# A change to a kernel

A Trainium2 kernel in Tile for eight cores. Each change is traced through the code before it is run; then its result is given, and at the end why.

## The inputs

From the reference program:

~~~python
D_MODEL = 2048
BATCH = 1
SEQ = 256
DEPTH = 1
CHUNK = 64
D_PLE = 256
FOX_HEAD_DIM = 64
FOX_WIDTH = D_MODEL // 2
FOX_HEADS = FOX_WIDTH // FOX_HEAD_DIM
Q_BLOCK = 128
SSD_HEAD_DIM = 64
SSD_WIDTH = D_MODEL // 2
SSD_HEADS = SSD_WIDTH // SSD_HEAD_DIM
SSD_GROUPS = 2
SSD_STATE = 128
SSD_CONV = 4
SSD_CONV_DIM = SSD_WIDTH + 2 * SSD_GROUPS * SSD_STATE
MIX_WIDTH = FOX_WIDTH + SSD_WIDTH
IN_SPLITS = [
    FOX_WIDTH,
    FOX_WIDTH,
    FOX_WIDTH,
    FOX_HEADS,
    SSD_WIDTH,
    SSD_GROUPS * SSD_STATE,
    SSD_GROUPS * SSD_STATE,
    SSD_WIDTH,
    SSD_HEADS,
]
IN_COLS = int(sum(IN_SPLITS))
D_FF = 5632
FFN_CONV = 3
EPS = 1e-6
kernel_name = "hybrid_fox_ssd_convffn_ple"
_drawn_inputs = setup_float32
def setup_float32(seed: int = 0) -> dict:
    key = jax.random.key(0)
    ks = jax.random.split(key, 24)
    f32 = jnp.float32
    def nrm(k, shape, scale):
        return jax.random.normal(k, shape, f32) * scale
    def gain(k, shape):
        return 1.0 + 0.05 * jax.random.normal(k, shape, f32)
    dt0 = jnp.exp(jax.random.uniform(ks[8], (DEPTH, SSD_HEADS), f32,
                                     np.log(1e-3).astype(np.float32), np.log(1e-1).astype(np.float32)))
    dt_bias = dt0 + jnp.log(-jnp.expm1(-dt0))
    return {
        "x": jax.random.normal(ks[0], (BATCH, SEQ, D_MODEL), f32),
        "p": jax.random.normal(ks[1], (DEPTH, BATCH, SEQ, D_PLE), f32),
        "mix_norm_w": gain(ks[2], (DEPTH, D_MODEL)),
        "w_in": nrm(ks[3], (DEPTH, D_MODEL, IN_COLS), D_MODEL ** -0.5),
        "fox_forget_bias": jax.random.uniform(ks[4], (DEPTH, FOX_HEADS), f32, 1.0, 4.0),
        "ssd_conv_w": nrm(ks[5], (DEPTH, SSD_CONV, SSD_CONV_DIM), SSD_CONV ** -0.5),
        "ssd_conv_b": nrm(ks[6], (DEPTH, SSD_CONV_DIM), 0.02),
        "ssd_dt_bias": dt_bias,
        "ssd_A_log": jnp.log(jax.random.uniform(ks[7], (DEPTH, SSD_HEADS), f32, 1.0, 16.0)),
        "ssd_D": gain(ks[9], (DEPTH, SSD_HEADS)),
        "ssd_norm_w": gain(ks[10], (DEPTH, SSD_WIDTH)),
        "w_out": nrm(ks[11], (DEPTH, MIX_WIDTH, D_MODEL), MIX_WIDTH ** -0.5),
        "ffn_norm_w": gain(ks[12], (DEPTH, D_MODEL)),
        "w_gate_up": nrm(ks[13], (DEPTH, D_MODEL, 2 * D_FF), D_MODEL ** -0.5),
        "ffn_conv_w": nrm(ks[14], (DEPTH, FFN_CONV, D_FF), FFN_CONV ** -0.5),
        "ffn_conv_b": nrm(ks[15], (DEPTH, D_FF), 0.02),
        "w_down": nrm(ks[16], (DEPTH, D_FF, D_MODEL), D_FF ** -0.5),
        "ple_norm_w": gain(ks[17], (DEPTH, D_MODEL)),
        "w_ple_gate": nrm(ks[18], (DEPTH, D_MODEL, D_MODEL), D_MODEL ** -0.5),
        "w_ple_proj": nrm(ks[19], (DEPTH, D_PLE, D_MODEL), D_PLE ** -0.5),
        "final_norm_w": gain(ks[20], (D_MODEL,)),
    }
def setup_float32(seed=0):
    import zlib
    import numpy as np
    out = dict(_drawn_inputs(seed))
    spreads = {}
    factors = {'ssd_conv_b': 3.428, 'ffn_conv_b': 6.964, 'ple_norm_w': 8.0}
    for name, (base, spread) in spreads.items():
        noise = np.random.default_rng([zlib.crc32(name.encode()), seed]).standard_normal(out[name].shape)
        drawn = base * np.exp(spread * noise) if base else spread * noise
        out[name] = __import__('jax').numpy.asarray(drawn.astype(out[name].dtype))
    for name, factor in factors.items():
        out[name] = (out[name] * factor).astype(out[name].dtype)
    return out
def setup_inputs():
    return {k: jnp.asarray(v).astype(jnp.bfloat16) for k, v in setup_float32(0).items()}
~~~

## The kernel

This version passes the check below. Parts that the changes do not touch are left out, as marked.

~~~python
from contextlib import ExitStack
from concourse import mybir
import concourse.bass as bass
ALU = mybir.AluOpType
AF = mybir.ActivationFunctionType
AX = mybir.AxisListType
AXES = ("core_a", "core_b", "hbm")
EPS = 1e-6
NEG = -1e30
DEPTH = 5
CS = (0, 128, 384)
def input_shard_spec():
    return {
        "fox_forget_bias": (None, AXES),
        "ssd_dt_bias": (None, AXES),
        "ssd_A_log": (None, AXES),
        "ssd_D": (None, AXES),
# ... lines 18 to 20 left out
        "ffn_conv_w": (None, None, AXES),
        "ffn_conv_b": (None, AXES),
# ... lines 23 to 34 left out
def kernel(tc, ins, outs):
    nc = tc.nc
    bf = mybir.dt.bfloat16
    f32 = mybir.dt.float32
    out = outs[0]
# ... lines 40 to 45 stand in the diff
            tc.psum_pool(name="mm", bufs=5) as PM, tc.psum_pool(name="mx", bufs=3) as PX, ExitStack() as es:
        ee = ExitStack()
        E = ee.enter_context(tc.sbuf_pool(name="early", bufs=1))
        win = ins["w_in"][0].rearrange("(k p) c -> p k c", p=128)
# ... lines 50 to 58 stand in the diff
            G.affine_select(out=c[:], in_=c[:], pattern=pattern, compare_op=op, fill=fill, base=0,
                            channel_multiplier=cm)
            return c
        idb = const("idb", bf, 0.0, 1.0, [[-1, 128]], 1, ALU.not_equal)
# ... lines 63 to 67 left out
        cbz = W.tile([128, 512], bf, name="cbz")
        V.memset(cbz[:], 0.0)
        on_h = W.tile([128, 128], bf, name="on_h")
        V.memset(on_h[:], 0.5)
        hp = W.tile([128, 4, 2], bf, name="hp")
        cvr = E.tile([4, 512], bf, name="cvr")
        pr2 = W.tile([5, 128], bf, name="pr2")
        G.dma_start(out=pr2[4:5, :], in_=ins["ssd_norm_w"][0:1, :])
        G.dma_start(out=pr2[0:2, :], in_=ins["ffn_norm_w"][0].rearrange("(a b) -> a b", b=128))
        G.dma_start(out=pr2[2:4, :], in_=ins["ple_norm_w"][0].rearrange("(a b) -> a b", b=128))
# ... lines 78 to 110 stand in the diff
            if len(chain) >= DEPTH:
                tc.add_manual_dep(d.ins, chain[-DEPTH].ins.name,
                                  mybir.DependencyInfo(mybir.DependencyClass.Sync, mybir.DependencyReason.DATA), reason="prefetch depth")
            chain.append(d)
        wo = W.tile([128, 16, 256], bf, name="wo")
        wov = ins["w_out"][0].rearrange("(k p) c -> p k c", p=128)
# ... lines 117 to 119 left out
        wguv = ins["w_gate_up"][0].rearrange("(k p) c -> p k c", p=128)
        for a, b in ((0, 384), (384, 704)):
            for g in range(2):
                for c in range(0, 16, 2):
                    wload(wgu[:, c:c + 2, g, a:b], wguv[:, c:c + 2, bass.ds(pid * 704 + (g * 5632 + a), b - a)])
        wd = W.tile([128, 8, 6, 256], bf, name="wd")
        V.memset(wd[64:128, :, 5, :], 0.0)
        wdv = ins["w_down"][0].rearrange("(r q) c -> r q c", q=704)
# ... lines 128 to 132 left out
        wload(pt[:], ins["p"][0, 0].rearrange("(t p) d -> p t d", p=128))
        wpp = W.tile([128, 2, 256], bf, name="wpp")
        wload(wpp[:], ins["w_ple_proj"][0].rearrange("(k p) c -> p k c", p=128))
        fnb = W.tile([128, 256], bf, name="fnb")
        wload(fnb[:], ins["final_norm_w"][:].partition_broadcast(128))
# ... lines 138 to 142 left out
        V.memset(onf[:], 1.0)
        oc2 = W.tile([128, 1], bf, name="oc2")
        V.memset(oc2[:], 1.0 / 2048)
        oc4 = W.tile([128, 1], bf, name="oc4")
# ... lines 147 to 153 stand in the diff
        es.enter_context(tc.manual_schedule(engines={mybir.EngineType.PE, mybir.EngineType.DVE, mybir.EngineType.Activation,
                                             mybir.EngineType.Pool}))
        def warm(n):
            ps = PM.tile([128, 512], f32, name="pm")
            for i in range(n):
# ... lines 159 to 168 stand in the diff
        rsb = W.tile([128, 2, 128], f32, name="rsb")
        junk = E.tile([128, 2048], bf, name="junk")
        def xprep(t):
            tsl = slice(t * 128, t * 128 + 128)
            for g in range(4):
                ps = PM.tile([128, 4, 128], bf, name="pm")
                for k in range(4):
                    kk = 4 * g + k
                    T.transpose(ps[:, k, :], xt[:, t, kk * 128:(kk + 1) * 128], idb[:])
                V.tensor_tensor(out=hT[:, 4 * g:4 * g + 4, tsl], in0=ps[:],
                                in1=mixw[:, 4 * g:4 * g + 4].unsqueeze(2).to_broadcast([128, 4, 128]), op=ALU.mult)
            S.activation(junk[:], xt[:, t, :], AF.Square, accum_out=ssq[:, t:t + 1])
            V.tensor_scalar(ssq[:, t:t + 1], ssq[:, t:t + 1], 1.0 / 2048, EPS, ALU.mult, ALU.add)
            G.tensor_tensor(out=rsc[:, t:t + 1], in0=ssq[:, t:t + 1], in1=mhalf[:], op=ALU.pow)
        def xstat(t):
            ps = PX.tile([128, 128], f32, name="px")
            T.matmul(ps[:], rsc[:, t:t + 1].to_broadcast([128, 128]), idf[:], start=True, stop=True)
            S.copy(rsb[:, t, :], ps[:])
        def rs(t, n):
            return rsb[:, t, :].unsqueeze(1).to_broadcast([128, n, 128])
        z4 = W.tile([128, 2, 4], f32, name="z4")
        sp = W.tile([128, 2, 4], f32, name="sp")
        e4 = W.tile([128, 2, 4], f32, name="e4")
# ... lines 192 to 205 stand in the diff
            S.activation(Ah[:], hp[:, 2, :], AF.Exp)
            S.activation(e4[:], e4[:], AF.Ln, bias=1.0)
        def gates_b():
            V.scalar_tensor_tensor(sp[:], z4[:], 0.0, e4[:], ALU.max, ALU.add)
# ... lines 210 to 222 stand in the diff
            V.tensor_copy(cvc[:], ps[:])
            for i in range(3):
                for k in range(4):
                    V.tensor_scalar(cdg[:, i, k, :], idb[:], cvc[:, i, k:k + 1], 0.5, ALU.mult, ALU.mult)
# ... lines 227 to 266 stand in the diff
        def bcol(ap):
            return ap.to_broadcast([128, 128])
        pes = {}
        def fox_a(t, hook=None):
            nk = t + 1
            sc = PX.tile([128, 2, 256], f32, name="px")
            for h in range(2):
                if h and hook:
                    hook()
                T.matmul(sc[:, h, 0:128 * nk], qT[:, h, t * 128:t * 128 + 128], kT[:, 0:128 * nk], start=True, stop=False)
# ... lines 277 to 280 left out
                T.matmul(sc[:, h, t * 128:t * 128 + 128], idb[:], mkq[:], start=False, stop=True)
            nm = K2.tile([128, 2], f32, name="nm")
            V.tensor_reduce(nm[:], sc[:, :, 0:128 * nk], AX.X, ALU.max, negate=True)
            pe = K2.tile([128, 2, 256], bf, name="pe")
            sm = K2.tile([128, 2], f32, name="sm")
            for h in range(2):
                S.activation(pe[:, h, 0:128 * nk], sc[:, h, 0:128 * nk], AF.Exp, bias=nm[:, h:h + 1],
                             accum_out=sm[:, h:h + 1])
            V.reciprocal(sm[:], sm[:])
            for h in range(2):
                V.tensor_scalar(pe[:, h, 0:128 * nk], pe[:, h, 0:128 * nk], sm[:, h:h + 1], None, ALU.mult)
            pes[t] = pe
        def fox_t(t):
            nk, pe = t + 1, pes[t]
            pT = PX.tile([128, 2, 2, 128], bf, name="px")
            for h in range(2):
                for b in range(nk):
                    T.transpose(pT[:, h, b, :], pe[:, h, b * 128:(b + 1) * 128], idb[:])
            pes[t] = pT
        def fox_v(t):
            nk, pT = t + 1, pes[t]
            pTs = K1.tile([128, 2, 2, 128], bf, name="pTs")
            V.tensor_copy(pTs[:, :, 0:nk, :], pT[:, :, 0:nk, :])
            yp = PX.tile([128, 128], f32, name="px")
            for h in range(2):
                for b in range(nk):
                    T.matmul(yp[:], vn[:, b, 64 * h:64 * h + 128], pTs[:, h, b, :], start=(h == 0 and b == 0),
                             stop=(h == 1 and b == nk - 1))
            S.copy(pay[t][:, 0:128], yp[:])
        def conv(t):
            tsl = slice(t * 128, t * 128 + 128)
            cv = PX.tile([128, 3, 128], f32, name="px")
            for i in range(3):
                for k in range(4):
                    T.matmul(cv[:, i, :], cdg[:, i, k, :], uc[:, i, t * 128 + k:t * 128 + k + 128], start=(k == 0), stop=False)
                T.matmul(cv[:, i, :], cbz[:, CS[i]:CS[i] + 128], on_h[:], start=False, stop=True)
            th = K2.tile([128, 3, 128], f32, name="th")
            S.activation(th[:], cv[:], AF.Tanh)
            V.scalar_tensor_tensor(xbc[:, :, tsl], th[:], 1.0, cv[:], ALU.add, ALU.mult)
        sst = ({}, {})
        def decay(t):
            ab = PX.tile([128, 4, 128], f32, name="px")
            for h in range(2):
                T.matmul(ab[:, h, :], bcol(dA[:, t, h:h + 1]), tri[:], start=True, stop=False)
                T.matmul(ab[:, h, :], idb[:], mkl[:], start=False, stop=True)
                if t == 1:
                    T.matmul(ab[:, 2 + h, :], bcol(dA[:, t, h:h + 1]), tri[:], start=True, stop=True)
            cl = PX.tile([128, 2, 2], f32, name="px")
            T.matmul(cl[:, 0, :], tri[:], dA[:, t, :], start=True, stop=True)
            if t == 1:
                T.matmul(cl[:, 1, :], sgt[:], dA[:, 0, :], start=True, stop=True)
            na = K2.tile([128, 2, 2], f32, name="na")
            V.tensor_scalar(na[:, 0, :], cl[:, 0, :], -1.0, None, ALU.mult)
            if t == 1:
                V.tensor_copy(na[:, 1, :], cl[:, 1, :])
            de = K1.tile([128, 4, 128], f32, name="de")
            for h in range(2):
                S.activation(de[:, h, :], ab[:, h, :], AF.Exp, bias=na[:, 0, h:h + 1])
                if t == 1:
                    S.activation(de[:, 2 + h, :], ab[:, 2 + h, :], AF.Exp, bias=na[:, 1, h:h + 1])
            sst[t]['de'] = de
# ... lines 342 to 349 stand in the diff
            de = sst[t]['de']
            gp = PX.tile([128, 2, 128], f32, name="px")
            T.matmul(gp[:, 0, :], xbc[:, 1, tsl], xbc[:, 2, tsl], start=True, stop=True)
            if t == 1:
                T.matmul(gp[:, 1, :], xbc[:, 1, 0:128], xbc[:, 2, tsl], start=True, stop=True)
# ... lines 355 to 361 stand in the diff
                    V.scalar_tensor_tensor(wm[:, 2 + h, :], de[:, 2 + h, :], sp[:, 0, 2 + h:3 + h], gp[:, 1, :],
                                           ALU.mult, ALU.mult)
            sst[t]['wm'] = wm
        def ssd_b(t):
            tsl = slice(t * 128, t * 128 + 128)
            tz, wm = sst[t]['tz'], sst[t]['wm']
            yp = PX.tile([128, 128], f32, name="px")
            T.matmul(yp[:], ddg[:], xbc[:, 0, tsl], start=True, stop=False)
            for h in range(2):
                hs = slice(64 * h, 64 * h + 128)
                if t == 1:
# ... lines 373 to 379 stand in the diff
            sst[t]['sq'] = sq
        def ssd_c(t):
            ss = PX.tile([128, 1], f32, name="px")
            T.matmul(ss[:], sst[t]['sq'][:], oc1[:], start=True, stop=True)
            V.tensor_scalar(pay[t].f[:, 128:129], ss[:], EPS / 8, None, ALU.add)
        def gather(dst, src, t):
            with tc.collective(replica_groups=groups, shared_outs=[dst.f[:]], sems=1, stream="s%d" % t) as cc:
                (recv,) = cc.sems
                inc = cc.remote_dma_broadcast_einops(dst.f[:], src.f[:], remote_sem=recv, repeat="R p f -> S p R f")
                cc.wait_inc(recv, inc, acquire=[dst.f[:]])
        def fold(out, v):
            a = K2.tile([128, 4], f32, name="fa")
            G.tensor_tensor(out=a[:], in0=v[:, 0:4], in1=v[:, 4:8], op=ALU.add)
            b = K2.tile([128, 2], f32, name="fb")
            G.tensor_tensor(out=b[:], in0=a[:, 0:2], in1=a[:, 2:4], op=ALU.add)
            G.tensor_tensor(out=out, in0=b[:, 0:1], in1=b[:, 1:2], op=ALU.add)
        def rstd_col(ev, late=False):
            st = K2.tile([128, 1], f32, name="st")
            (V.tensor_reduce if late else fold)(st[:], ev.f[:, :, 128:129].rearrange("p r o -> p (r o)"),
                                                *((AX.X, ALU.add) if late else ()))
            G.tensor_tensor(out=st[:], in0=st[:], in1=mhalf[:], op=ALU.pow)
            return st
        def rstd_bc(st, name):
            ps = PX.tile([128, 128], f32, name="px")
            T.matmul(ps[:], bcol(st[:]), idf[:], start=True, stop=True)
# ... lines 405 to 419 stand in the diff
        def pay_b(dst, sqs, col, scale=1.0):
            ss = PX.tile([128, 1], f32, name="px")
            for i, q in enumerate(sqs):
                T.matmul(ss[:], q, col, start=(i == 0), stop=(i == len(sqs) - 1))
            V.tensor_scalar(dst, ss[:], scale * EPS / 8, None, ALU.add)
        def out_proj(t, st):
            tsl = slice(t * 128, t * 128 + 128)
            sq = K2.tile([128, 2, 128], bf, name="sqx")
            for j in range(2):
                ps = PM.tile([128, 2, 128], f32, name="pm")
                js = slice(128 * j, 128 * j + 128)
                for k in range(8):
                    T.matmul(ps[:, 1, :], wo[:, 8 + k, js], yev[t][:, k, 128:256], start=(k == 0), stop=(k == 7))
                for k in range(8):
                    T.matmul(ps[:, 0, :], wo[:, k, js], yev[t][:, k, 0:128], start=(k == 0), stop=False)
                T.matmul(ps[:, 0, :], idb[:], xoT[:, j, tsl], start=False, stop=True)
                if j == 0:
                    r = rstd_bc(st, "rs1")
                tm = K2.tile([128, 128], f32, name="tm")
                V.tensor_tensor(out=tm[:], in0=ps[:, 1, :], in1=r[:], op=ALU.mult)
                V.tensor_tensor(out=x1[:, j, tsl], in0=ps[:, 0, :], in1=tm[:], op=ALU.add)
# ... lines 441 to 447 stand in the diff
                n = 128 if i < 5 else 64
                T.transpose(ps[0:n, i, :], fcr[:, i * 128:i * 128 + n], idb[0:4, 0:4])
            V.tensor_scalar(fcc[:, 0:5, :], ps[:, 0:5, :], 0.5, None, ALU.mult)
            V.tensor_scalar(fcc[0:64, 5, :], ps[0:64, 5, :], 0.5, None, ALU.mult)
        def tail_weights():
            for g in range(2):
                V.tensor_copy(wtl[:, :, 64 * g:64 * g + 64], wgu[:, :, g, 640:704])
        def gate_up(t, g, hooks={}):
            def h(k):
                return hev[t][:, k // 2, (k % 2) * 128:(k % 2) * 128 + 128]
            gsl = slice(2 + t * 128, 130 + t * 128)
            tl = (3 * g, 3 * g + 1, 3 * g + 2)
            nu = 3 - g
            ps = PM.tile([128, 4, 128], f32, name="pm")
            for i, m in enumerate(tl):
                for k in range(16):
                    w = wgu[:, k, 0, m * 128:m * 128 + 128] if m < 5 else wtl[:, k, :]
                    T.matmul(ps[:, i, :], w, h(k), start=(k == 0), stop=(k == 15))
                if i in hooks:
                    hooks[i]()
            if g == 0:
                self_r[t] = rstd_bc(self_r[t], "rs2")
# ... lines 470 to 477 left out
            pu = PM.tile([128, 4, 128], f32, name="pm")
# ... lines 479 to 483 left out
            for i, m in enumerate(tl):
                n = 128 if m < 5 else 64
                o = t * 128
                S.activation(cv[0:n, i, :], gs[0:n, m, o + 2:o + 130], AF.Identity, bias=fcc[0:n, m, 3:4],
                             scale=fcc[0:n, m, 2:3])
# ... lines 489 to 500 left out
        def gather_act(t, g):
            with tc.collective(replica_groups=groups, shared_outs=[aev[t][g][:]], sems=1, stream="a%d" % g) as cc:
                (recv,) = cc.sems
                inc = cc.remote_dma_broadcast_einops(aev[t][g][:], act[t][:, g, :, :].rearrange("p i f -> p (i f)"),
                                                     remote_sem=recv, repeat="R p f -> S p R f")
                cc.wait_inc(recv, inc, acquire=[aev[t][g][:]])
        hp2 = VF(W.tile([128, 129], f32, name="hp2"))
        hpj = [VF(W.tile([128, 64 + j], f32, name="hpj%d" % j)) for j in range(2)]
        def down(t, j, hooks={}):
            tsl = slice(t * 128, t * 128 + 128)
            ps = PM.tile([128, 128], f32, name="pm")
            n = 0
            for g in range(2):
                for r in range(8):
                    for i in range(3):
# ... lines 516 to 518 left out
                        if n in hooks:
                            hooks[n]()
            V.tensor_tensor(out=x2[t][:, j, :], in0=ps[:], in1=x1[:, j, tsl], op=ALU.add)
        def x2_tok(t):
            ps = PX.tile([128, 256], f32, name="px")
# ... lines 524 to 530 stand in the diff
            for j in range(2):
                for t in range(2):
                    T.transpose(ps[:, j, t * 128:t * 128 + 128], pt[:, t, j * 128:j * 128 + 128], idb[:])
            V.tensor_copy(pT[:], ps[:])
        def ple_proj_b():
            for t in range(2):
                ps = PX.tile([128, 256], f32, name="px")
                for j in range(2):
                    T.matmul(ps[:], pT[:, j, t * 128:t * 128 + 128], wpp[:, j, :], start=(j == 0), stop=(j == 1))
                V.tensor_scalar(pjh[:, t, :], ps[:], 0.5, None, ALU.mult)
        pay4 = [VF(W.tile([128, 129], f32, name="pay4%d" % t)) for t in range(2)]
        def ple(t, hooks={}):
# ... lines 543 to 545 left out
            V.tensor_reduce(st[:], sv.rearrange("p r o -> p (r o)"), AX.X, ALU.add)
            G.tensor_tensor(out=st[:], in0=st[:], in1=mhalf[:], op=ALU.pow)
            pc = [PM.tile([128, 128], f32, name="pm") for c in range(2)]
            n = 0
            for j in range(2):
                for c in range(2):
                    for r in range(8):
# ... lines 553 to 556 left out
                        if n in hooks:
                            hooks[n]()
            th = K1.tile([128, 256], f32, name="thp")
            x3 = K1.tile([128, 256], f32, name="x3")
            sq = K2.tile([128, 256], bf, name="sq4")
            cs = [slice(0, 128), slice(128, 256)]
            for c in range(2):
                S.activation(th[:, cs[c]], pc[c][:], AF.Tanh, scale=st[:])
            for c in range(2):
                V.scalar_tensor_tensor(th[:, cs[c]], th[:, cs[c]], 1.0, pjh[:, t, cs[c]], ALU.add, ALU.mult)
                V.tensor_tensor(out=x3[:, cs[c]], in0=th[:, cs[c]], in1=x2n[t][:, cs[c]], op=ALU.add)
                S.activation(sq[:, cs[c]], x3[:, cs[c]], AF.Square, accum_out=ss[:, c:c + 1])
            V.tensor_scalar(ss[:, 0:1], ss[:, 0:1], 1.0 / 2048, EPS / 8, ALU.mult, ALU.add)
            V.tensor_tensor(out=pay4[t][:, 0:256], in0=x3[:], in1=fnb[:], op=ALU.mult)
            V.tensor_scalar(pay4[t].f[:, 128:129], ss[:, 1:2], 1.0 / 2048, ss[:, 0:1], ALU.mult, ALU.add)
        def final(t):
            st = rstd_col(oev[t], late=True)
            ov = out[0].rearrange("(t p) (r d) -> p t r d", p=128, r=8)
            V.tensor_scalar(oev[t][:, 0:4, 0:256], oev[t][:, 0:4, 0:256], st[:], None, ALU.mult)
            S.activation(oev[t][:, 4:6, 0:256], oev[t][:, 4:6, 0:256], AF.Copy, scale=st[:])
            V.tensor_scalar(oev[t][:, 6:8, 0:256], oev[t][:, 6:8, 0:256], st[:], None, ALU.mult)
# ... lines 578 to 628 stand in the diff
        hev.append(VF(L.tile([128, 8, 129], f32, name="hev1")))
        act = [L.tile([128, 2, 3, 128], bf, name="act%d" % t) for t in range(2)]
        for t in range(2):
            G.memset(act[t][64:128, 1, 2, :], 0.0)
        aev = [[L.tile([128, 8, 384], bf, name="aev%d%d" % (t, g)) for g in range(2)] for t in range(2)]
        x2 = [L.tile([128, 2, 128], f32, name="x2%d" % t) for t in range(2)]
        sq2 = L.tile([128, 2, 2, 128], bf, name="sq2")
        x2n = [L.tile([128, 256], f32, name="x2n%d" % t) for t in range(2)]
# ... lines 637 to 656 stand in the diff
        gather_act(1, 0)
        ple_proj_a()
        gate_up(1, 1)
        gather_act(1, 1)
        ple_proj_b()
        down(0, 0)
        pay_a(hp2[:, 0:128], sq2[:, 0, 0, :], x2[0][:, 0, :], plw, 0)
        down(0, 1)
        pay_a(hp2[:, 128:256], sq2[:, 0, 1, :], x2[0][:, 1, :], plw, 1)
        down(1, 0, {16: lambda: pay_b(hp2.f[:, 128:129], [sq2[:, 0, 0, :], sq2[:, 0, 1, :]], oc4[:], 4.0),
                    32: lambda: x2_tok(0)})
        gather(pev0, hp2, 0)
        pay_a(hpj[0][:, 0:128], sq2[:, 1, 0, :], x2[1][:, 0, :], plw, 0)
        gather(pevj[0], hpj[0], 1)
        down(1, 1)
        pay_a(hpj[1][:, 0:128], sq2[:, 1, 1, :], x2[1][:, 1, :], plw, 1)
        ple(0, {8: lambda: pay_b(hpj[1].f[:, 64:65], [sq2[:, 1, 0, :], sq2[:, 1, 1, :]], oc4[:], 4.0)})
        gather(pevj[1], hpj[1], 2)
        x2_tok(1)
        gather(oev[0], pay4[0], 0)
        ple(1)
        gather(oev[1], pay4[1], 1)
        final(0)
        final(1)
~~~

## The check

Each version is built for the chip and then run in the instruction-level simulator with its race detector on. The run must end, and the outputs must be finite and agree with the reference within bounds. A version can fail by a data race, a semaphore race, a deadlock, NaN or inf, wrong values, a read of memory that it has not written, or a refusal by the build. The simulator fills memory that was never written with NaN and refuses most reads of bytes that still belong to an earlier tile. Tile gives a tile its slot at its first write; tiles of one tag take their slots in the order in which the code first writes them, while other ready work may be reordered; a deadlock over slots is found when the kernel is built. The race detector takes semaphore waits and drains, with what follows from them, as order. Queue order serves between TensorE's matmuls and transposes, except in the row-tile case below; on another engine it does not order a compute instruction's write after an earlier compute instruction's read, whatever the distance. It also counts as data races, when nothing orders them, two engines on one PSUM bank and 32-partition quadrant, reads included; two matmuls from different row tiles of one tiling mode into one bank and quadrant; and two Pool instructions in which different Q7 cores both read or both write the same 16 partitions, the cores being counted from each operand's start partition. A wait on an engine's compute instruction covers its earlier compute instructions. Most reads of SBUF or PSUM bytes last written under another tensor's name are refused, padding included.

## Change 1, to the kernel above

~~~diff
--- before.py
+++ after.py
@@ -40,6 +40,13 @@
     V, S, G, T = nc.vector, nc.scalar, nc.gpsimd, nc.tensor
     pid = nc.partition_id()
     grp = pid // 4
+    lane = pid & 3
+    slot_a = lane * (1 - grp) * 2
+    slot_a1 = slot_a + grp * 3 + 1
+    slot_b = lane * 2
+    rot = (pid + 1) & 3
+    src = pid // 2
+    srcr = (src + 3) & 3
     groups = [list(range(8))]
     with tc.sbuf_pool(name="w", bufs=1) as W, tc.sbuf_pool(name="wk", bufs=2) as K2, \
             tc.sbuf_pool(name="wk1", bufs=1) as K1, \
@@ -50,9 +57,10 @@
         xv = ins["x"][0].rearrange("(t p) d -> p t d", p=128)
         xt = E.tile([128, 2, 2048], bf, name="xt")
         nc.sync.dma_start(out=xt[:, 0, :], in_=xv[:, 0, :])
-        pr = W.tile([16, 128], bf, name="pr")
-        S.dma_start(out=pr[:], in_=ins["mix_norm_w"][0].rearrange("(a b) -> a b", b=128))
-        wfd = E.tile([128, 16, 4], bf, name="wfd")
+        pr = W.tile([18, 128], bf, name="pr")
+        S.dma_start(out=pr[0:16, :], in_=ins["mix_norm_w"][0].rearrange("(a b) -> a b", b=128))
+        wfd = E.tile([128, 2, 32], bf, name="wfd")
+        xo = W.tile([128, 2, 256], bf, name="xo")
         def const(name, dt, base, fill, pattern, cm, op):
             c = W.tile([128, 128], dt, name=name)
             G.memset(c[:], base)
@@ -78,33 +86,29 @@
         fcr = E.tile([4, 768], bf, name="fcr")
         cw = ins["ssd_conv_w"][0]
         cb = ins["ssd_conv_b"]
-        offs = {
-            "xs": pid * 128 + 3088, "B": grp * 128 + 4112, "C": grp * 128 + 4368,
-            "z": pid * 128 + 4624, "k": pid * 128 + 1024, "q": pid * 128, "v": pid * 128 + 2048,
-        }
-        wi = {}
-        for n in ("xs", "B", "C", "z", "k", "q", "v"):
-            wi[n] = E.tile([128, 16, 128], bf, name="wi_" + n)
-            nc.sync.dma_start(out=wi[n][:], in_=win[:, :, bass.ds(offs[n], 128)])
-            if n == "xs":
-                nc.sync.dma_start(out=wfd[:, :, 0:2], in_=win[:, :, bass.ds(pid * 2 + 3072, 2)])
-                nc.sync.dma_start(out=wfd[:, :, 2:4], in_=win[:, :, bass.ds(pid * 2 + 5648, 2)])
-                for i, p in enumerate(("fox_forget_bias", "ssd_dt_bias")):
-                    nc.sync.dma_start(out=hp[:, i, :], in_=ins[p][0].partition_broadcast(128))
-                nc.sync.dma_start(out=xt[:, 1, :], in_=xv[:, 1, :])
-            elif n == "B":
-                for i, p in enumerate(("ssd_A_log", "ssd_D")):
-                    nc.sync.dma_start(out=hp[:, 2 + i, :], in_=ins[p][0].partition_broadcast(128))
-                for a, m, o in ((0, 128, pid * 128), (128, 384, grp * 128 + 1024)):
-                    nc.sync.dma_start(out=cvr[:, a:a + m], in_=cw[:, bass.ds(o, m)])
-            elif n == "C":
-                for a, m, o in ((0, 128, pid * 128), (128, 384, grp * 128 + 1024)):
-                    nc.sync.dma_start(out=cbz[0:1, a:a + m], in_=cb[:, bass.ds(o, m)])
-            elif n == "k":
-                nc.sync.dma_start(out=fcr[0:3, 0:704], in_=ins["ffn_conv_w"][0])
-                nc.sync.dma_start(out=fcr[3:4, 0:704], in_=ins["ffn_conv_b"][0:1, :])
-        xo = W.tile([128, 2, 256], bf, name="xo")
+        wi = [E.tile([128, 16, 256], bf, name="wi%d" % i) for i in range(3)]
+        offs = (pid * 256 + 3088, pid * 256, rot * 256 + grp * (4624 - 2048) + 2048)
+        def wi_load(i, a, b):
+            nc.sync.dma_start(out=wi[i][:, a:b, :], in_=win[:, a:b, bass.ds(offs[i], 256)])
+        wi_load(0, 0, 8)
         nc.sync.dma_start(out=xo[:], in_=xv[:, :, bass.ds(pid * 256, 256)])
+        nc.sync.dma_start(out=pr[16:18, :], in_=ins["mix_norm_w"][0, bass.ds(pid * 256, 256)].rearrange("(a b) -> a b", b=128))
+        wrow = ins["w_in"][0, bass.ds(pid * 256, 256), :].rearrange("(k p) c -> p k c", p=128)
+        nc.sync.dma_start(out=wfd[:, :, 0:16], in_=wrow[:, :, 3072:3088])
+        nc.sync.dma_start(out=wfd[:, :, 16:32], in_=wrow[:, :, 5648:5664])
+        nc.sync.dma_start(out=xt[:, 1, :], in_=xv[:, 1, :])
+        wi_load(0, 8, 16)
+        for i, p in enumerate(("fox_forget_bias", "ssd_dt_bias", "ssd_A_log", "ssd_D")):
+            nc.sync.dma_start(out=hp[:, i, :], in_=ins[p][0].partition_broadcast(128))
+        wi_load(1, 0, 8)
+        for a, m, o in ((0, 128, pid * 128), (128, 384, grp * 128 + 1024)):
+            nc.sync.dma_start(out=cvr[:, a:a + m], in_=cw[:, bass.ds(o, m)])
+            nc.sync.dma_start(out=cbz[0:1, a:a + m], in_=cb[:, bass.ds(o, m)])
+        wi_load(1, 8, 16)
+        wi_load(2, 0, 8)
+        wi_load(2, 8, 16)
+        nc.sync.dma_start(out=fcr[0:3, 0:704], in_=ins["ffn_conv_w"][0])
+        nc.sync.dma_start(out=fcr[3:4, 0:704], in_=ins["ffn_conv_b"][0:1, :])
         chain = []
         def wload(out, in_):
             d = nc.sync.dma_start(out=out, in_=in_)
@@ -147,7 +151,7 @@
         V.memset(oc4[:], 4.0 / 2048)
         oc1 = W.tile([128, 1], bf, name="oc1")
         V.memset(oc1[:], 1.0 / 1024)
-        uc = W.tile([128, 3, 259], bf, name="uc")
+        uc = E.tile([128, 3, 259], bf, name="uc")
         V.memset(uc[:, :, 0:3], 0.0)
         gs = W.tile([128, 6, 258], bf, name="gs")
         V.memset(gs[:], 0.0)
@@ -159,10 +163,15 @@
                 T.matmul(ps[:], wrm[:, 0:128], wrm[:], start=True, stop=True)
         warm(7)
         prT = W.tile([128, 32], f32, name="prT")
-        ps = PX.tile([128, 32], bf, name="px")
-        T.transpose(ps[:, 0:16], pr[:], idb[0:16, 0:16])
-        V.tensor_copy(prT[:, 0:16], ps[:, 0:16])
-        mixw, ffw, plw, sdw = prT[:, 0:16], prT[:, 16:18], prT[:, 18:20], prT[:, 20:21]
+        mixw, mixo, ffw, plw, sdw = prT[:, 0:16], prT[:, 16:18], prT[:, 18:20], prT[:, 20:22], prT[:, 22:23]
+        def mix_cols():
+            ps = PX.tile([128, 32], bf, name="px")
+            T.transpose(ps[:, 0:16], pr[0:16, :], idb[0:16, 0:16])
+            V.tensor_copy(prT[:, 0:16], ps[:, 0:16])
+        def mixo_cols():
+            ps = PX.tile([128, 32], bf, name="px")
+            T.transpose(ps[:, 0:18], pr[:], idb[0:18, 0:18])
+            V.tensor_copy(mixo, ps[:, 16:18])
         ssq = W.tile([128, 2], f32, name="ssq")
         rsc = W.tile([128, 2], f32, name="rsc")
         hT = E.tile([128, 16, 256], bf, name="hT")
@@ -192,14 +201,36 @@
         dA = W.tile([128, 2, 2], f32, name="dA")
         Ah = W.tile([128, 2], f32, name="Ah")
         hb = hp[:, 0:2, :].rearrange("p a b -> p (a b)")
-        pg = PX.tile([128, 2, 4], f32, name="px")
-        def gates_mm(t):
-            for k in range(16):
-                T.matmul(pg[:, t, :], hT[:, k, t * 128:t * 128 + 128], wfd[:, k, :], start=(k == 0), stop=(k == 15))
+        xoT = W.tile([128, 2, 256], bf, name="xoT")
+        wfs = E.tile([128, 2, 32], bf, name="wfs")
+        sF = E.tile([128, 8, 2, 4], f32, name="sF")
+        rxF = E.tile([128, 8, 8], f32, name="rxF")
+        z8 = W.tile([128, 2, 4], f32, name="z8")
+        def alltoall(dst, src, stream):
+            with tc.collective(replica_groups=groups, shared_outs=[dst], sems=1, stream=stream) as cc:
+                (recv,) = cc.sems
+                inc = cc.remote_dma_broadcast_einops(dst, src, remote_sem=recv, rearrange="R P S F -> S P R F")
+                cc.wait_inc(recv, inc, acquire=[dst])
+        def gates_mm():
+            mixo_cols()
+            ps = PX.tile([128, 2, 256], bf, name="px")
+            for j in range(2):
+                for t in range(2):
+                    T.transpose(ps[:, j, t * 128:t * 128 + 128], xo[:, t, j * 128:j * 128 + 128], idb[:])
+            S.copy(xoT[:], ps[:])
+            V.tensor_tensor(out=wfs[:], in0=wfd[:], in1=mixo.unsqueeze(2).to_broadcast([128, 2, 32]), op=ALU.mult)
+            pf = PX.tile([128, 2, 32], f32, name="px")
+            for t in range(2):
+                for j in range(2):
+                    T.matmul(pf[:, t, :], xoT[:, j, t * 128:t * 128 + 128], wfs[:, j, :], start=(j == 0), stop=(j == 1))
+            for c in (0, 2):
+                V.tensor_copy(sF[:, :, :, c:c + 2].rearrange("p d t c -> p t d c"),
+                              pf[:, :, 8 * c:8 * c + 16].rearrange("p t (d c) -> p t d c", c=2))
+            alltoall(rxF[:], sF[:].rearrange("p d t c -> p d (t c)"), "f")
         def gates_a():
-            ps = pg
+            V.tensor_reduce(z8[:].rearrange("p t c -> p (t c)"), rxF[:].rearrange("p r f -> p f r"), AX.X, ALU.add)
             for t in range(2):
-                V.scalar_tensor_tensor(z4[:, t, :], ps[:, t, :], rsc[:, t:t + 1], hb, ALU.mult, ALU.add)
+                V.scalar_tensor_tensor(z4[:, t, :], z8[:, t, :], rsc[:, t:t + 1], hb, ALU.mult, ALU.add)
             V.tensor_scalar(z4[:, :, 0:2], z4[:, :, 0:2], -1.0, None, ALU.mult)
             V.scalar_tensor_tensor(e4[:], z4[:], -1.0, z4[:], ALU.mult, ALU.max)
             S.activation(e4[:], e4[:], AF.Exp, scale=-1.0)
@@ -210,13 +241,13 @@
             for t in range(2):
                 V.scalar_tensor_tensor(dA[:, t, :], sp[:, t, 2:4], -1.0, Ah[:], ALU.mult, ALU.mult)
         cvc = W.tile([128, 3, 4], f32, name="cvc")
-        cdg = W.tile([128, 3, 4, 128], bf, name="cdg")
+        cdg = E.tile([128, 3, 4, 128], bf, name="cdg")
         dcl = W.tile([128, 1], f32, name="dcl")
-        ddg = W.tile([128, 128], bf, name="ddg")
+        ddg = E.tile([128, 128], bf, name="ddg")
         def ssd_params():
             ps = PX.tile([128, 32], bf, name="px")
             T.transpose(ps[:, 0:5], pr2[:], idb[0:5, 0:5])
-            V.tensor_copy(prT[:, 16:21], ps[:, 0:5])
+            V.tensor_copy(prT[:, 18:23], ps[:, 0:5])
             ps = PX.tile([128, 3, 4], bf, name="px")
             for i in range(3):
                 T.transpose(ps[:, i, :], cvr[:, CS[i]:CS[i] + 128], idb[0:4, 0:4])
@@ -227,40 +258,63 @@
             V.tensor_copy(dcl[0:64, :], hp[0:64, 3, 0:1])
             V.tensor_copy(dcl[64:128, :], hp[64:128, 3, 1:2])
             V.tensor_scalar(ddg[:], idb[:], dcl[:], None, ALU.mult)
-        qT = W.tile([128, 2, 256], bf, name="qT")
+        qT = E.tile([128, 2, 256], bf, name="qT")
         V.memset(qT[:], 0.0)
-        kT = W.tile([128, 256], bf, name="kT")
-        vn = W.tile([128, 2, 192], bf, name="vn")
+        kT = E.tile([128, 256], bf, name="kT")
+        vn = E.tile([128, 2, 192], bf, name="vn")
         V.memset(vn[:, :, 64:128], 0.0)
-        zh = W.tile([128, 256], f32, name="zh")
+        zT = E.tile([128, 256], bf, name="zT")
+        vT = E.tile([128, 256], bf, name="vT")
         def ends(ap):
             return ap.rearrange("p (a b) -> p a b", a=3)[:, 0:3:2, :]
-        def proj(n, t, mid=None):
-            tsl = slice(t * 128, t * 128 + 128)
-            ps = PM.tile([128, 128], f32, name="pm")
-            for k in range(16):
-                a, b = wi[n][:, k, :], hT[:, k, tsl]
-                if n == "v":
-                    a, b = b, a
-                T.matmul(ps[:], a, b, start=(k == 0), stop=(k == 15))
-            if mid:
-                mid(t)
-            if n in ("xs", "B", "C"):
-                V.tensor_tensor(out=uc[:, ("xs", "B", "C").index(n), 3 + t * 128:131 + t * 128], in0=ps[:],
-                                in1=rsb[:, t, :], op=ALU.mult)
-            elif n == "z":
-                V.scalar_tensor_tensor(zh[:, tsl], ps[:], 0.5, rsb[:, t, :], ALU.mult, ALU.mult)
-            elif n == "k":
-                V.tensor_tensor(out=kT[:, tsl], in0=ps[:], in1=rsb[:, t, :], op=ALU.mult)
-            elif n == "q":
-                for h in range(2):
-                    hs = slice(64 * h, 64 * h + 64)
-                    V.scalar_tensor_tensor(qT[hs, h, tsl], ps[hs, :], 0.125, rsb[hs, t, :], ALU.mult, ALU.mult)
-            else:
-                V.tensor_scalar(ends(vn[:, t, :]), ps[:].rearrange("p (a b) -> p a b", a=2), rsc[:, t:t + 1], None,
-                                ALU.mult)
-        xbc = W.tile([128, 3, 256], bf, name="xbc")
-        xn = W.tile([128, 2, 192], bf, name="xn")
+        sA = xt[:].rearrange("p t d -> p (t d)")[:, 0:3584].rearrange("p (s f) -> p s f", s=14)
+        sB = junk[:].rearrange("p (s f) -> p s f", s=8)
+        rxA = E.tile([128, 8, 256], bf, name="rxA")
+        rxB = E.tile([128, 8, 256], bf, name="rxB")
+        def rs2(n):
+            return rsb[:].rearrange("p t f -> p (t f)").unsqueeze(1).to_broadcast([128, n, 256])
+        pA = []
+        def proj_a(t, e, ks=(0, 16)):
+            if not pA:
+                pA.append(PM.tile([128, 2, 256], f32, name="pm"))
+            for k in range(*ks):
+                T.matmul(pA[0][:, e, t * 128:t * 128 + 128], wi[0][:, k, e * 128:e * 128 + 128],
+                         hT[:, k, t * 128:t * 128 + 128], start=(k == 0), stop=(k == 15))
+        def send_a():
+            xc = E.tile([128, 2, 256], bf, name="xc")
+            V.tensor_tensor(out=xc[:], in0=pA[0][:], in1=rs2(2), op=ALU.mult)
+            for e, o in ((0, slot_a), (1, slot_a1)):
+                V.tensor_copy(sA[:, bass.ds(o, 4), :], xc[:, e:e + 1, :].to_broadcast([128, 4, 256]))
+            alltoall(rxA[:], sA[:, 0:8, :], "xa")
+        def recv_a():
+            V.tensor_copy(uc[:, 0:1, 3:259], rxA[:, bass.ds(src, 1), :])
+            V.tensor_copy(uc[:, 1:3, 3:259], rxA[:, 4:6, :])
+        def proj_b(i, hooks={}):
+            ps = PM.tile([128, 2, 256], f32, name="pm")
+            n = 0
+            for e in range(2):
+                for k in range(16):
+                    T.matmul(ps[:, e, :], wi[i][:, k, e * 128:e * 128 + 128], hT[:, k, :], start=(k == 0), stop=(k == 15))
+                    n += 1
+                    if n in hooks:
+                        hooks[n]()
+                V.tensor_tensor(out=sB[:, bass.ds((slot_b if i == 1 else rot * 2) + e, 1), :],
+                                in0=ps[:, e:e + 1, :], in1=rs2(1), op=ALU.mult)
+        def recv_b():
+            for h in range(2):
+                hs = slice(64 * h, 64 * h + 64)
+                V.tensor_scalar(qT[hs, h:h + 1, :], rxB[hs, bass.ds(src, 1), :], 0.125, None, ALU.mult)
+            V.tensor_copy(kT[:].unsqueeze(1), rxB[:, bass.ds(src + 4, 1), :])
+            S.copy(zT[:].unsqueeze(1), rxB[:, bass.ds(srcr + 4, 1), :])
+            S.copy(vT[:].unsqueeze(1), rxB[:, bass.ds(srcr, 1), :])
+        def v_tok():
+            ps = PX.tile([128, 2, 128], bf, name="px")
+            for t in range(2):
+                T.transpose(ps[:, t, :], vT[:, t * 128:t * 128 + 128], idb[:])
+            for t in range(2):
+                V.tensor_copy(ends(vn[:, t, :]), ps[:, t, :].rearrange("p (a b) -> p a b", a=2))
+        xbc = E.tile([128, 3, 256], bf, name="xbc")
+        xn = E.tile([128, 2, 192], bf, name="xn")
         V.memset(xn[:, :, 64:128], 0.0)
         pay = [VF(W.tile([128, 129], f32, name="pay%d" % t)) for t in range(2)]
         yev = [VF(W.tile([128, 8, 129], f32, name="yev%d" % t)) for t in range(2)]
@@ -342,8 +396,8 @@
         def zgate(t):
             tsl = slice(t * 128, t * 128 + 128)
             tz = K2.tile([128, 128], f32, name="tz")
-            S.activation(tz[:], zh[:, tsl], AF.Tanh)
-            V.scalar_tensor_tensor(tz[:], tz[:], 1.0, zh[:, tsl], ALU.add, ALU.mult)
+            S.activation(tz[:], zT[:, tsl], AF.Tanh, scale=0.5)
+            V.scalar_tensor_tensor(tz[:], tz[:], 1.0, zT[:, tsl], ALU.add, ALU.mult)
             sst[t]['tz'] = tz
         def ssd_a(t):
             tsl = slice(t * 128, t * 128 + 128)
@@ -355,7 +409,7 @@
             xp = PX.tile([128, 128], bf, name="px")
             T.transpose(xp[:], xbc[:, 0, tsl], idb[:])
             V.tensor_copy(ends(xn[:, t, :]), xp[:].rearrange("p (a b) -> p a b", a=2))
-            wm = K1.tile([128, 4, 128], bf, name="wm")
+            wm = E.tile([128, 2 + 2 * t, 128], bf, name="wm%d" % t)
             for h in range(2):
                 V.scalar_tensor_tensor(wm[:, h, :], de[:, h, :], sp[:, t, 2 + h:3 + h], gp[:, 0, :], ALU.mult, ALU.mult)
                 if t == 1:
@@ -373,7 +427,7 @@
                     T.matmul(yp[:], xn[:, 0, hs], wm[:, 2 + h, :], start=False, stop=False)
                 T.matmul(yp[:], xn[:, t, hs], wm[:, h, :], start=False, stop=(h == 1))
             yg = K2.tile([128, 128], f32, name="yg")
-            V.tensor_tensor(out=yg[:], in0=yp[:], in1=tz[:], op=ALU.mult)
+            V.scalar_tensor_tensor(yg[:], yp[:], 0.5, tz[:], ALU.mult, ALU.mult)
             sq = K2.tile([128, 128], bf, name="sqy")
             S.activation(sq[:], yg[:], AF.Square)
             V.tensor_scalar(pay[t][:, 128:256], yg[:], sdw, None, ALU.mult)
@@ -405,15 +459,8 @@
             r = K2.tile([128, 128], f32, name=name)
             S.copy(r[:], ps[:])
             return r
-        xoT = W.tile([128, 2, 256], bf, name="xoT")
         x1 = W.tile([128, 2, 256], f32, name="x1")
         hp1 = [VF(W.tile([128, 129], f32, name="hp1%d" % t)) for t in range(2)]
-        def xres():
-            ps = PX.tile([128, 2, 256], bf, name="px")
-            for j in range(2):
-                for t in range(2):
-                    T.transpose(ps[:, j, t * 128:t * 128 + 128], xo[:, t, j * 128:j * 128 + 128], idb[:])
-            V.tensor_copy(xoT[:], ps[:])
         def pay_a(dst, sq, x, w, j):
             V.tensor_scalar(dst, x, w[:, j:j + 1], None, ALU.mult)
             S.activation(sq, x, AF.Square)
@@ -441,7 +488,6 @@
                 pay_a(hp1[t][:, 128 * j:128 * j + 128], sq[:, j, :], x1[:, j, tsl], ffw, j)
             return lambda: pay_b(hp1[t].f[:, 128:129], [sq[:, 0, :], sq[:, 1, :]], oc2[:])
         fcc = W.tile([128, 6, 4], f32, name="fcc")
-        wtl = W.tile([128, 16, 128], bf, name="wtl")
         def ffn_params():
             ps = PX.tile([128, 6, 4], bf, name="px")
             for i in range(6):
@@ -524,7 +570,6 @@
             for j in range(2):
                 T.transpose(ps[:, j * 128:j * 128 + 128], x2[t][:, j, :], idf[:])
             S.copy(x2n[t][:], ps[:])
-        pjh = W.tile([128, 2, 256], f32, name="pjh")
         pT = W.tile([128, 2, 256], bf, name="pT2")
         def ple_proj_a():
             ps = PX.tile([128, 2, 256], bf, name="px")
@@ -578,51 +623,50 @@
             nc.sync.dma_start(out=ov[:, t, 0:4, :], in_=oev[t][:, 0:4, 0:256])
             nc.sync.dma_start(out=ov[:, t, 4:8, :], in_=oev[t][:, 4:8, 0:256])
         hev = [VF(W.tile([128, 8, 129], f32, name="hev0"))]
+        mix_cols()
         xprep(0)
+        warm(2)
+        proj_a(0, 0, (0, 8))
+        gates_mm()
+        proj_a(0, 0, (8, 16))
+        proj_a(0, 1)
+        xprep(1)
+        xstat(0)
         warm(4)
-        proj("xs", 0, xstat)
-        warm(4)
-        xprep(1)
-        gates_mm(0)
-        warm(4)
-        proj("B", 0)
-        gates_mm(1)
-        proj("xs", 1, xstat)
+        proj_a(1, 0)
+        xstat(1)
+        proj_a(1, 1)
+        send_a()
         gates_a()
         ssd_params()
-        proj("C", 0)
-        gates_b()
+        proj_b(1, {16: gates_b})
         decay(0)
+        recv_a()
         conv(0)
-        proj("z", 0)
-        ssd_a(0)
+        proj_b(2, {8: lambda: (ssd_a(0), conv(1)), 24: lambda: (decay(1), ffn_params())})
+        alltoall(rxB[:], sB, "xb")
+        ssd_a(1)
+        warm(12)
+        recv_b()
         zgate(0)
-        proj("B", 1)
+        fox_a(0)
+        v_tok()
         ssd_b(0)
-        proj("k", 0)
+        fox_a(1)
         ssd_c(0)
-        proj("C", 1)
-        proj("q", 0)
-        conv(1)
-        fox_a(0)
-        proj("z", 1)
-        proj("v", 0)
         fox_t(0)
         fox_v(0)
         gather(yev[0], pay[0], 0)
-        xres()
-        proj("k", 1)
         zgate(1)
-        proj("q", 1)
-        ffn_params()
-        fin0 = out_proj(0, rstd_col(yev[0]))
-        proj("v", 1)
-        fin0()
+        ssd_b(1)
+        fox_t(1)
+        ssd_c(1)
+        fox_v(1)
+        gather(yev[1], pay[1], 1)
+        warm(8)
+        out_proj(0, rstd_col(yev[0]))()
         gather(hev[0], hp1[0], 0)
-        decay(1)
-        ssd_a(1)
-        fox_a(1)
-        ssd_b(1)
+        out_proj(1, rstd_col(yev[1]))()
         self_r[0] = rstd_col(hev[0])
         ee.close()
         L = es.enter_context(tc.sbuf_pool(name="late", bufs=1, reuse_waits="tile"))
@@ -637,20 +681,17 @@
         pev0 = yev[0]
         pevj = [VF(L.tile([128, 8, 64 + j], f32, name="pevj%d" % j)) for j in range(2)]
         oev = hev
+        pjh = L.tile([128, 2, 256], f32, name="pjh")
+        wtl = L.tile([128, 16, 128], bf, name="wtl")
         wpg = L.tile([128, 16, 256], bf, name="wpg")
         wpgv = ins["w_ple_gate"][0].rearrange("(k p) c -> p k c", p=128)
         for h in range(8):
             wload(wpg[:, 2 * h:2 * h + 2, :], wpgv[:, 2 * h:2 * h + 2, :])
-        def mix_end():
-            fox_v(1)
-            gather(yev[1], pay[1], 1)
-        gate_up(0, 0, {0: lambda: (ssd_c(1), fox_t(1)), 1: mix_end})
-        st1 = rstd_col(yev[1])
+        gather(hev[1], hp1[1], 1)
+        gate_up(0, 0)
         gather_act(0, 0)
-        fin1 = out_proj(1, st1)
         tail_weights()
-        gate_up(0, 1, {2: fin1})
-        gather(hev[1], hp1[1], 1)
+        gate_up(0, 1)
         self_r[1] = rstd_col(hev[1])
         gather_act(0, 1)
         gate_up(1, 0)
~~~

### Trace

1. Hunks in order.
- Index scalars from `pid`: `lane`, `slot_a`, `slot_a1`, `slot_b`, `rot`, `src`, `srcr`.
- `pr` grows to 18 rows, `wfd` becomes [128,2,32], and `xo` is made earlier.
- Seven `wi_*` tiles become three of [128,16,256], and the load order changes.
- `uc`, `cdg`, `ddg`, `qT`, `kT`, `vn`, `xbc`, `xn` move to pool E.
- `prT` columns shift by two for `mixo`.
- The gates use partial sums and an all-to-all `rxF`. `proj_a`/`send_a`/`recv_a` and `proj_b`/`recv_b` exchange through `sA`, `sB`, `rxA`, `rxB`.
- `zgate` and `yg` move a factor 0.5, and `wm` becomes `wm0`/`wm1` in E.
- `xres` goes, `wtl` and `pjh` move to L, and the main sequence is reordered.

2. Columns. The splits start at q 0, k 1024, v 2048, forget 3072, xs 3088, B 4112, C 4368, z 4624, dt 5648. `pid * 256 + 3088` gives xs for cores 0–3, B for 4, C for 5, and unused z for 6 and 7. `pid * 256` gives q for 0–3 and k for 4–7. The third offset gives v at 2048+256·rot for 0–3 and z at 4624+256·rot for 4–7. Its largest end is 768+2576+2048+256 = 5648, inside 5664.

3. Do the send slots of A reach the right cores? Core 0: `slot_a` 0, `slot_a1` 1. The e=0 copy fills slots 0–3, then e=1 fills 1–4, leaving slot 0 with half 0 and slot 1 with half 1. Core 3: 6 and 7, so slots 6–9 then 7–10, leaving slot 6 = e0 and slot 7 = e1. Core 4: 0 and 0+3+1 = 4, so slots 0–3 hold B group 0 and slots 4–7 group 1.
The loosest bound, 6+3+1+4 = 14, equals `s=14`. Receiver 5 has `src` 2 and reads core 2's slot 5 = half 1, columns 2·256+128 = 5·128. `rxA[:, 4:6, :]` is B and C. The indices agree.

4. And B? Core 1 has lane 1, rot 2: q goes to slots 2,3 and v block 2 to slots 4,5. Core 3: rot 0, q to slots 6,7 and v to slots 0,1. Lane and rot never coincide, so no slot is written twice.
Receiver 5: q from core 2, k from core 6 (lane 2), `srcr` = (2+3)&3 = 1, so v from core 1 (rot 2) and z from core 5 (rot (5+1)&3 = 2). Receiver 0: srcr 3, core 3 has rot 0. All right.

5. Are slots sent that nobody wrote? `sA[:, 0:8, :]` covers xt elements 0–2047, exactly `xt[:, 0, :]`, filled by the load under that same name. `sB` views `junk`, filled whole by the Square in `xprep`, which runs for both t before `proj_b`. Stale slots therefore hold finite data and are not read at the receiver.
Overwriting xt follows the transposes and the Square of `xprep(1)` in code. These are reads on PE and ScalarE before a VectorE write of one tile, so Tile emits the waits.

6. Gates. `wrow` takes rows pid·256+k·128+p; `pr[16:18]` holds the same rows of `mix_norm_w`, and `mixo` is columns 16:18 after `mixo_cols`. `xoT[:, j]` holds the same channels.
`pf[:, t, 0:16]` is forget and 16:32 dt; the copy with c=2 reads 8·2 = 16 to 32 and lands in `sF[..., 2:4]`. Each destination d gets heads 2d, 2d+1. Summing `rxF` over r restores the full contraction, scaled by `rsc` and offset by `hb` in order forget, dt. `rsc[:, 1]` comes from `xprep(1)`, before `gates_a`.

7. `prT`: `ssd_params` writes 18:23 from pr2 rows ffn 0–1, ple 2–3, ssd 4. The names are 18:20, 20:22, 22:23. These match.

8. PSUM groups in `pA`: four 128-column groups share one bank of 2 KiB. As the Trainium skill's PSUM page states, a start flag clears the bank's bits but not its data, so open groups that each set a start flag in the same bank and 32-partition quadrant, as these do, must not interleave. Group (0,0) runs k 0–7, then `gates_mm` uses px banks, then k 8–15, and only then (0,1), (1,0), (1,1). PE is in the manual schedule, so that order holds. No group is cleared while open.

9. Is there a slot deadlock? pA holds one of five pm slots until `send_a`. `xprep(1)` takes four and `warm(4)` one more. The warm tile needs one xprep slot back, released by a VectorE product with no dependence on warm. Tile allocates from a free pool, so pA's age does not matter.
The px tag has three slots. `gates_mm` takes three, each evacuated at once. In the hook at n=8, `gp` and `xp` live together, then `cv`; at n=24, `ab`, `cl`, then the ffn tile. Each is read by instructions already preceding the next need.

10. In `proj_b`, VectorE reads e=0 of a bank that PE then fills for e=1: a collision? Both touch one tile, and Tile serializes two engines on one bank of one tensor. The e=1 start matmul therefore waits for the read.

11. Lifetimes. `de` has one slot: `ssd_a(0)` (n=8) reads it before `decay(1)` (n=24) writes the next. `wm0` and `wm1` are separate; `wm1` has 4 rows, covering `2 + h`. `pe` has two slots for t=0 and 1. `st` has two: the third, `self_r[0]`, follows `out_proj(0)`'s use.

12. Arithmetic. tanh(0.5z)+1 times z, times 0.5 at `yg`, is silu(z), as the old half-scaled `zh` gave. q keeps 0.125; v is scaled by `rs2` along tokens while channel-major, then transposed in `v_tok`. `qT`, `vn`, `xn` keep their zeroed parts, and `uc` its first three columns.

13. Moves around `ee.close()`. Uses of E tiles, the last being `ssd_b(1)` and `fox_v(1)`, precede it; `ffn_params` with `fcr` runs in a hook. `wtl` and `pjh` are bound before `tail_weights` and `ple_proj_b` are called, and both are written whole. `hev[1]` in L is gathered after its creation; its reuse of E bytes goes through `reuse_waits="tile"` and the collective's acquire.

14. Space in bytes: E rises from about 52 KB to about 70 KB; W and K1 lose about 17.7 KB (`uc`, `cdg`, `zh`, `wtl`, `pjh`, `wm` and others). L is about 55 KB, below E. The net is nearly flat.

15. Operand legality. Dynamic slices of SBUF tiles sit on free dimensions of VectorE and ScalarE operands, and those of DMA operands on the DRAM side. No Pool instruction touches PSUM. `yg` has one PSUM tensor. The 18-column bf16 transpose has an even count. Whether the builder accepts the product `lane * (1 - grp) * 2` and three further streams cannot be read from the printed lines.

16. Weighing. No fault was followed to a failure. The riskiest new access is the partly stale send of `sA`/`sB` with rank-dependent slots; `rxA[:, bass.ds(src, 1), :]`, `rxA[:, 4:6, :]` and the `srcr` reads touch only slots that the named senders wrote. The remaining doubt lies in the builder's treatment of the register expressions and the exchange primitive. The forecast is a pass.

Verdict before the run: it passes the check (chance of passing: 80 in 100).

### Result

The version passed the check.

## Why change 1 passed

A near version deadlocked:

~~~text
concourse.bass_interp.DeadlockException: Deadlock detected!
Tile wm_695 (needed by I-696, InstTensorScalarPtr from kernel.py::414) is waiting for a slot of tag 'wm' (without tag= or offset=, a tile's tag is its name) of pool 'wk1' (bufs=1); all of that tag's slots are held by wm_609.
If the tiles on a line above must be live at the same time, raise bufs= for their tag or give some of them another tag.
Core 0, ins I-697, InstTensorScalarPtr from kernel.py::416 deadlocked waiting for instruction I-696, InstTensorScalarPtr from kernel.py::414 to start in instruction I-697
[cut]
~~~

From that version to this one:

~~~diff
--- before.py
+++ after.py
@@ -410,5 +410,5 @@
             T.transpose(xp[:], xbc[:, 0, tsl], idb[:])
             V.tensor_copy(ends(xn[:, t, :]), xp[:].rearrange("p (a b) -> p a b", a=2))
-            wm = K1.tile([128, 4, 128], bf, name="wm")
+            wm = E.tile([128, 2 + 2 * t, 128], bf, name="wm%d" % t)
             for h in range(2):
                 V.scalar_tensor_tensor(wm[:, h, :], de[:, h, :], sp[:, t, 2 + h:3 + h], gp[:, 0, :], ALU.mult, ALU.mult)
~~~

The place that broke in the near version is the slot of `wm`. The new sequence calls `ssd_a(0)` in a `proj_b(2, ...)` hook, then `ssd_a(1)`, and only later `ssd_b(0)`, whose matmuls read `wm` of t=0. Both are therefore live together. The kernel before the change also had one slot, `K1.tile([128, 4, 128], bf, name="wm")`, but was protected by order: there `ssd_b(0)` came before `ssd_a(1)`.

The near version keeps the new order with the old line. Its message says that `wm_695` waits for a slot of tag `wm` in pool `wk1` (bufs=1), held by `wm_609`, and that I-696 cannot start. The likely rest of the cycle comes from the code. VectorE and PE are in `manual_schedule`. `recv_b()` follows I-696 on VectorE, `fox_a(0)` needs its `qT`, and `ssd_b(0)`, which would free `wm_609`, follows `fox_a(0)` on PE.

The passing line `wm = E.tile([128, 2 + 2 * t, 128], bf, name="wm%d" % t)` gives two tags, `wm0` and `wm1`, so neither waits for the other. `wm1` has the four rows that `2 + h` needs. The rule, that tiles of one tag share the pool's slots, comes from the message.

On a chip. No chip run of this version is shown, and a pass in the simulator leaves that open.

The trace in hindsight. The forecast was right. Step 11 decided it: "`wm0` and `wm1` are separate". It gave no reason; that `ssd_a(1)` now precedes `ssd_b(0)` goes unsaid, and step 9's deadlock question covers only PSUM tags. Step 13 credits the collective's acquire with too much: it makes this core's later accesses of `hev[1]` wait for the announced count, and does not hold the peers' pushes off the old E bytes. The recounts agree: 14 slots in `sA`, the largest column end 5648 inside 5664, E at 51840 bytes before and 69650 after over the printed tiles, 17682 bytes leaving W and K1, and 55360 in L. The space step rests on printed tiles only, as some lines are left out. The result settles step 15's doubt: the register products and the streams "f", "xa" and "xb" build and run in the simulator."}

To carry over. When a reordering puts the second producer of a one-slot tag before the last reader of the first tile, check that the two tiles have separate tags or enough `bufs`, or, failing that, that nothing, neither data that it needs nor the order of manually scheduled engines, directly or through other instructions, places that reader behind the waiting write.
